# A change to a kernel

A Trainium2 kernel in raw Bass. Each change is traced through the code before it is run; then its result is given, and at the end why.

## The inputs

From the reference program:

~~~python
D_MODEL = 1024
BATCH = 1
SEQ = 2048
DEPTH = 1
DEC_BATCH = 8
DEC_SEQ = 8
PAST_LEN = 4096
PAGE_SIZE = 128
MIX_WIDTH = D_MODEL
ATT_HEADS = 8
ATT_KV_HEADS = 2
ATT_HEAD_DIM = 64
ATT_GROUP = ATT_HEADS // ATT_KV_HEADS
WINDOW = 128
ATT_BLOCK = WINDOW
ATT_SCALE = ATT_HEAD_DIM ** -0.5
ML_HEADS = 4
ML_V_DIM = 128
ML_QK_DIM = 64
ML_CHUNK = 64
ML_SCALE = ML_QK_DIM ** -0.5
D_FF = 2816
CONV_W = 3
EPS = 1e-6
ATT_Q_W = ATT_HEADS * ATT_HEAD_DIM
ATT_KV_W = ATT_KV_HEADS * ATT_HEAD_DIM
ML_QK_W = ML_HEADS * ML_QK_DIM
ML_V_W = ML_HEADS * ML_V_DIM
IN_WIDTH = ATT_Q_W + 2 * ATT_KV_W + 2 * ML_QK_W + 2 * ML_V_W + 2 * ML_HEADS
kernel_name = "hymba_swa_sink_mlstm_convffn_step"
_drawn_inputs = setup_inputs
def setup_inputs(seed: int = 0) -> dict:
    key = jax.random.key(seed)
    ks = jax.random.split(key, 24)
    f32 = jnp.float32
    nrm = lambda k, shape, s: jax.random.normal(k, shape, f32) * s
    b_gates = jnp.concatenate([
        nrm(ks[11], (DEPTH, ML_HEADS), 0.1),
        3.0 + nrm(ks[12], (DEPTH, ML_HEADS), 0.5)], axis=-1)
    return {
        "x_prompt": nrm(ks[0], (BATCH, SEQ, D_MODEL), 1.0),
        "x_sample": nrm(ks[1], (DEC_BATCH, DEC_SEQ, D_MODEL), 1.0),
        "cache_attn_k": nrm(ks[2], (DEPTH, DEC_BATCH, WINDOW, ATT_KV_HEADS, ATT_HEAD_DIM), 1.0),
        "cache_attn_v": nrm(ks[3], (DEPTH, DEC_BATCH, WINDOW, ATT_KV_HEADS, ATT_HEAD_DIM), 1.0),
        "state_mlstm_C": nrm(ks[4], (DEPTH, DEC_BATCH, ML_HEADS, ML_V_DIM, ML_QK_DIM), 0.1),
        "state_mlstm_n": nrm(ks[5], (DEPTH, DEC_BATCH, ML_HEADS, ML_QK_DIM), 0.1),
        "state_mlstm_m": nrm(ks[6], (DEPTH, DEC_BATCH, ML_HEADS), 1.0),
        "cache_ffn_conv": nrm(ks[7], (DEPTH, DEC_BATCH, CONV_W - 1, D_FF), 1.0),
        "norm_mix_w": 1.0 + nrm(ks[8], (DEPTH, D_MODEL), 0.02),
        "w_in": nrm(ks[9], (DEPTH, D_MODEL, IN_WIDTH), D_MODEL ** -0.5),
        "b_gates": b_gates,
        "q_norm_w": 1.0 + nrm(ks[13], (DEPTH, ATT_HEAD_DIM), 0.02),
        "k_norm_w": 1.0 + nrm(ks[14], (DEPTH, ATT_HEAD_DIM), 0.02),
        "sinks": nrm(ks[15], (DEPTH, ATT_HEADS), 0.5),
        "ml_norm_w": 1.0 + nrm(ks[16], (DEPTH, ML_V_W), 0.02),
        "w_out": nrm(ks[17], (DEPTH, MIX_WIDTH, D_MODEL), MIX_WIDTH ** -0.5),
        "norm_ffn_w": 1.0 + nrm(ks[18], (DEPTH, D_MODEL), 0.02),
        "w_ffn_in": nrm(ks[19], (DEPTH, D_MODEL, 2 * D_FF), D_MODEL ** -0.5),
        "conv_w": nrm(ks[20], (DEPTH, CONV_W, D_FF), CONV_W ** -0.5),
        "conv_b": nrm(ks[21], (DEPTH, D_FF), 0.02),
        "w_down": nrm(ks[22], (DEPTH, D_FF, D_MODEL), D_FF ** -0.5),
    }
def setup_inputs(seed=0):
    import zlib
    import numpy as np
    out = dict(_drawn_inputs(seed))
    spreads = {}
    factors = {'q_norm_w': 8.0,
     'k_norm_w': 2.9,
     'sinks': 64.0,
     'ml_norm_w': 6.984,
     'norm_ffn_w': 2.904,
     'conv_b': 5.636}
    for name, (base, spread) in spreads.items():
        noise = np.random.default_rng([zlib.crc32(name.encode()), seed]).standard_normal(out[name].shape)
        drawn = base * np.exp(spread * noise) if base else spread * noise
        out[name] = __import__('jax').numpy.asarray(drawn.astype(out[name].dtype))
    for name, factor in factors.items():
        out[name] = (out[name] * factor).astype(out[name].dtype)
    return out
~~~

## The kernel

This version passes the check below. Parts that the changes do not touch are left out, as marked.

~~~python
from contextlib import ExitStack
import concourse.bass as bass
from concourse import mybir
F32 = mybir.dt.float32
F32R = mybir.dt.float32r
ALU = mybir.AluOpType
ACT = mybir.ActivationFunctionType
AX = mybir.AxisListType.X
P = 128
D = 1024
KC = D // P
SEQ = 2048
NT = SEQ // P
SB, ST = 8, 8
NS = SB * ST
HQ, HKV, HD = 8, 2, 64
GQ = HQ // HKV
WIN = 128
MH, MQK, MV = 4, 64, 128
# ... lines 20 to 27 left out
ATT_W = HQ * HD + 2 * HKV * HD
QW = HQ * HD
KVW = HKV * HD
MLQ = MH * MQK
# ... lines 32 to 37 stand in the diff
    @property
    def n(self):
        return 2 * self.i + self.c
    @property
    def h(self):
        return self.i + self.c // 2
    def __add__(self, k):
        return Tile(self.i, self.c + k)
    def __sub__(self, k):
        return Tile(self.i, self.c - k)
def wait(eng, sem, value):
    if isinstance(value, int) and value <= 0:
        return
    eng.wait_ge(sem, value)
class Steps:
    def __init__(self, sem, per=1):
        self.sem, self.per = sem, per
    def mark(self, ins):
        ins.then_inc(self.sem, 1)
    def wait(self, eng, tile, step=None):
        step = self.per - 1 if step is None else step
        wait(eng, self.sem, self.per * tile.n + step + 1)
class Landed:
    def __init__(self, sems, per=1):
        self.sems, self.per = sems, per
    def mark(self, dma, tile):
        dma.then_inc(self.sems[tile.p], 16)
    def wait(self, eng, tile):
        wait(eng, self.sems[tile.p], 16 * self.per * (tile.h + 1))
def mm3(nc, out, a_hi, a_lo, b_hi, b_lo, first, last):
    nc.tensor.matmul(out, a_hi, b_hi, start=first, stop=False)
    nc.tensor.matmul(out, a_hi, b_lo, start=False, stop=False)
    return nc.tensor.matmul(out, a_lo, b_hi, start=False, stop=last)
class Stage:
    def __init__(self, nc, ctx, tag):
        self.nc, self.ctx, self.tag, self.sems = nc, ctx, tag, []
        ctx.callback(self.clear)
# ... lines 75 to 77 left out
    def sb(self, name, shape, dt=F32):
        return self.ctx.enter_context(self.nc.sbuf_tensor(f"{self.tag}_{name}", shape, dt))
    def twin(self, name, shape):
        at = (self.nc.sbuf_base + 31) // 32 * 32
        raw = self.sb(f"{name}_raw", shape)
        return raw, self.nc.alloc_sbuf_tensor_at(f"{self.tag}_{name}_lo", shape, F32R, offset=at)
    def sem(self, name):
        self.sems.append(self.nc.alloc_semaphore(name=f"{self.tag}_{name}"))
        return self.sems[-1]
    def steps(self, name, per=1):
        return Steps(self.sem(name), per)
    def landed(self, name, per=1):
        return Landed([self.sem(f"{name}0"), self.sem(f"{name}1")], per)
    def banks(self):
        return [self.ctx.enter_context(self.nc.psum_tensor(f"{self.tag}_bank{b}", [P, 512], F32)) for b in range(8)]
def tiles_loop(eng, step, first, last, peel=14):
# ... lines 94 to 100 left out
class Weight:
    def __init__(self, keep, name, width):
        self.width = width
        at = (keep.nc.sbuf_base + 31) // 32 * 32
        self.offset = at
        raw = keep.sb(f"{name}_raw", [P, KC * width])
        self.raw = raw[:, :].rearrange("p (c n) -> p c n", c=KC)
        self.lo_buf = keep.nc.alloc_sbuf_tensor_at(f"{keep.tag}_{name}_lo", [P, KC * width], F32R, offset=at)
        self.lo = self.lo_buf[:, :].rearrange("p (c n) -> p c n", c=KC)
        self.landed = [keep.sem(f"{name}_landed{n}") for n in range(KC // 2)]
    def load(self, sp, columns):
        self.loads = 2 * 16 * len(columns)
        for c in range(KC):
            at = 0
            for src in columns:
                n = src.shape[-1]
                sp.dma_start(self.raw[:, c, at:at + n], src[c * P:(c + 1) * P, :]).then_inc(self.landed[c // 2], 16)
                at += n
    def use(self, k, name):
        self.hi_buf = k.sb(f"{name}_hi", [P, KC * self.width], F32R)
        self.hi = self.hi_buf[:, :].rearrange("p (c n) -> p c n", c=KC)
        self.rounded, self.split = k.sem(f"{name}_rounded"), k.sem(f"{name}_split")
    def use_over(self, k, offset):
        self.hi_buf = k.nc.alloc_sbuf_tensor_at(f"{k.tag}_next_hi", [P, KC * self.width], F32R, offset=offset)
        self.hi = self.hi_buf[:, :].rearrange("p (c n) -> p c n", c=KC)
        self.hi_offset = offset
        self.rounded, self.split = k.sem("next_rounded"), k.sem("next_split")
    def round(self, nc, act, chunks=range(KC)):
        for c in chunks:
            act.wait_ge(self.landed[c // 2], self.loads)
            nc.scalar.activation(self.hi[:, c, :], self.raw[:, c, :], ACT.Copy).then_inc(self.rounded, 1)
    def subtract(self, nc, dve, chunks=range(KC)):
        for c in chunks:
# ... lines 134 to 139 stand in the diff
        built, landed = k.sem("built"), k.sem("landed")
        block = ctx.enter_context(nc.Block())
        @block.sync
        def _(sp):
# ... lines 144 to 150 left out
            ):
                sp.dma_start(dst[:, :], src).then_inc(landed, 16)
# ... lines 153 to 162 left out
        def _(pool):
# ... lines 164 to 188 left out
            select(C["sel_j"][:, :].rearrange("k (a j t) -> k a j t", j=GQ, t=ST), [[0, P // 32], [-1, GQ], [0, ST]], 0, 1, 1.0)
            select(C["mask_s8"][:, :], [[1, WIN + ST]], 0, -1, NEG, op=ALU.is_gt)
            select(C["mask_s8"][:, :], [[-1, WIN + ST]], WIN, 1, NEG, op=ALU.is_ge)
# ... lines 192 to 208 stand in the diff
        xvar = k.sb("xvar", [P, 1])
        xr = k.sb("xr", [P, 1])
        qss = k.sb("qss", [P, HQ + HKV])
        qvar = k.sb("qvar", [P, HQ + HKV])
        qr = k.sb("qr", [P, HQ + HKV])
        qu = k.sb("qu", [P, QW + KVW])
        qn = k.sb("qn", [P, QW])
        kn = k.sb("kn", [P, KVW])
# ... lines 217 to 232 left out
        ckT = k.sb("ckT", [P, SB, WIN + ST])
        vnew = k.sb("vnew", [ST, SB, KVW])
        qTs = k.sb("qTs", [P, SB, GQ * ST])
        mask_s = k.sb("mask_s", [P, WIN + ST])
        sink_s = k.sb("sink_s", [P, HKV])
        ss = k.sb("ss", [P, 4, WIN + ST])
# ... lines 239 to 245 stand in the diff
        x_square = k.steps("x_square")
        x_var = k.steps("x_var")
# ... lines 248 to 252 left out
        h_out = k.landed("h_out", 2)
        proj = k.steps("proj", 2)
        z_ready = k.steps("z_ready", 2)
# ... lines 256 to 260 left out
        qk_normed = k.steps("qk_normed", 2)
        v_kept = k.steps("v_kept")
        qk_turned = k.steps("qk_turned", 2)
        q_kept = k.steps("q_kept")
        k_kept = k.steps("k_kept")
# ... lines 266 to 274 left out
        o_ready = k.steps("o_ready")
        o_out = k.landed("o_out")
        k_out, v_out = k.sem("k_out"), k.sem("v_out")
        def rows(t):
            return NS if t.c == NT else P
        samp = Tile(0, NT)
# ... lines 281 to 292 stand in the diff
            def load_x(t):
                x_normed.wait(sp, t - 2)
                if t.c == NT:
                    x_in.mark(sp.dma_start(x[0:NS, t.p, :], ins["x_sample"].rearrange("b t d -> (b t) d")), t)
# ... lines 297 to 308 left out
            def store_o(t):
                o_ready.wait(sp, t)
# ... lines 311 to 313 left out
            sp.dma_start(ck[:, :, :], ins["cache_attn_k"][0].rearrange("b s k d -> s b (k d)")).then_inc(s_in, 16)
            sp.dma_start(cv[:, :, :], ins["cache_attn_v"][0].rearrange("b s k d -> s b (k d)")).then_inc(s_in, 16)
            for b_ in range(SB):
                for cache, out in ((ins["cache_attn_k"], outs["k_sample"]), (ins["cache_attn_v"], outs["v_sample"])):
                    sp.dma_start(out[0, b_, 0:WIN - ST].rearrange("s k d -> s (k d)"),
                                 cache[0, b_, ST:WIN].rearrange("s k d -> s (k d)")).then_inc(s_out, 16)
            store_h(Tile(0, 0))
            load_ahead(sp)
            def period(t):
                load_x(t + 2) if not (isinstance(t.c, int) and isinstance(t.i, int) and t.c + 2 > NT) else None
                store_h(t + 1)
# ... lines 325 to 330 stand in the diff
            v_kept.wait(sp, last)
            sp.dma_start(outs["v_prompt"][0, 0].rearrange("s k d -> s (k d)"), v[:, last.p, :]).then_inc(v_out, 16)
            z_ready.wait(sp, samp)
            vs = z[0:NS, samp.p, QW + KVW:ATT_W]
            for b_ in range(SB):
                rows_b = z[b_ * ST:(b_ + 1) * ST, samp.p, QW + KVW:ATT_W]
                sp.dma_start(vnew[:, b_, :], rows_b).then_inc(s_vnew, 16)
                sp.dma_start(outs["v_sample"][0, b_, WIN - ST:WIN].rearrange("s k d -> s (k d)"), rows_b).then_inc(s_out, 16)
# ... lines 339 to 348 stand in the diff
            h_out.wait(sp, samp - 1)
            o_out.wait(sp, last)
            o_out.wait(sp, last - 1)
        @block.tensor
        def _(pe):
            def turn_h(t):
                r = rows(t)
                x_normed.wait(pe, t)
                for b in range(2):
                    if b == 0:
                        q_kept.wait(pe, t - 2)
                    elif not (isinstance(t.i, int) and t.c < 2):
                        z_ready.wait(pe, t - 1, 0)
# ... lines 362 to 366 left out
            def project(t, g):
                r = rows(t)
                lo, hi = ((0, QW), (QW, ATT_W))[g]
                if g == 0:
                    h_split.wait(pe, t)
                z_ready.wait(pe, t - 1, g)
                for c in range(KC):
                    if isinstance(t.i, int) and t.c == 0 and g == 0:
                        pe.wait_ge(w.split, c + 1)
                    a = slice(c * P, c * P + r)
                    ins_ = mm3(nc, bank[g][0:r, 0:hi - lo], h_hi[:, t.p, a], h_lo[:, t.p, a],
                               w.hi[:, c, lo:hi], w.lo[:, c, lo:hi], c == 0, c == KC - 1)
                proj.mark(ins_)
            def turn_p(t, first=False):
                for b in range(4):
                    s_exp.wait(pe, t, b // 2)
                    for hh in range(2):
                        h = 2 * b + hh
                        for part in ((1,) if first else (0, 1)):
                            at = hh * 256 + part * P
                            ins_ = nc.tensor.transpose(bank[4 + b][:, at:at + P],
                                                       s[:, h * 256 + part * P:h * 256 + (part + 1) * P], C["ident"][:, :])
                    p_turned.mark(ins_)
# ... lines 390 to 394 left out
                    ins_ = nc.tensor.transpose(bank[2][:, j * P:j * P + r], qn[0:r, j * P:(j + 1) * P], C["ident"][0:r, 0:r])
                qk_turned.mark(ins_)
                o_ready.wait(pe, t - 2)
                qk_turned.mark(nc.tensor.transpose(bank[3][:, 0:r], kn[0:r, :], C["ident"][0:r, 0:r]))
            def values(t, first=False):
# ... lines 400 to 403 left out
                for h in range(HQ):
                    kv = h // GQ
# ... lines 406 to 433 left out
            def period(t):
                static = isinstance(t.i, int)
# ... lines 436 to 442 left out
                if not (static and t.c == 0):
                    values(t - 1, first=static and t.c == 1)
# ... lines 445 to 468 stand in the diff
                part = slice(kv * HD, (kv + 1) * HD)
                for b4 in range(4):
# ... lines 471 to 482 stand in the diff
            for g in range(4):
                kv, bq = g // 2, g % 2
                for b4 in range(4):
                    b_ = bq * 4 + b4
                    out = bank[3][b4 * 32:(b4 + 1) * 32, g * HD:(g + 1) * HD]
                    nc.tensor.matmul(out, psT[:, g, b4 * 32:(b4 + 1) * 32], cv[:, b_, kv * HD:(kv + 1) * HD], start=True, stop=False)
# ... lines 489 to 494 stand in the diff
                r = rows(t)
                x_in.wait(act, t)
# ... lines 497 to 499 left out
            def round_h(t):
                r = rows(t)
                h_out.wait(act, t - 2)
                proj.wait(act, t - 2)
# ... lines 504 to 508 left out
            def keep_z(t, g):
                r = rows(t)
                lo, hi = ((0, QW), (QW, ATT_W))[g]
                proj.wait(act, t, g)
                if g == 0:
                    z_scaled.wait(act, t - 2)
                else:
                    v_kept.wait(act, t - 2)
                z_ready.mark(nc.scalar.activation(z[0:r, t.p, lo:hi], bank[g][0:r, 0:hi - lo], ACT.Copy))
# ... lines 518 to 532 left out
            def keep_p(t, first=False):
                for b in range(2):
                    p_turned.wait(act, t, b)
                    pv.wait(act, t - 1)
                    parts = slice(1, 2) if first else slice(0, 2)
                    dst = pT[:, b * 512:(b + 1) * 512].rearrange("p (h a r) -> p h a r", h=2, a=2)[:, :, parts, :]
                    src = bank[4 + b][:, :].rearrange("p (h a r) -> p h a r", h=2, a=2)[:, :, parts, :]
                    p_kept_a.mark(nc.scalar.activation(dst, src, ACT.Copy))
# ... lines 541 to 547 left out
            def period(t):
                static = isinstance(t.i, int)
                ahead = not (static and t.c + 2 > NT)
# ... lines 551 to 559 left out
                else:
                    next_w.round(nc, act, range(3))
# ... lines 562 to 581 stand in the diff
                r = rows(t)
                x_square.wait(dve, t)
# ... lines 584 to 591 left out
            def split_h(t):
                r = rows(t)
                for b in range(2):
                    h_rounded.wait(dve, t, b)
                    src = h_bank[b][:, :].rearrange("p (c r) -> p c r", c=4)[:, :, 0:r]
                    hi = h_hi[:, t.p, b * 512:(b + 1) * 512].rearrange("p (c r) -> p c r", c=4)[:, :, 0:r]
# ... lines 598 to 619 left out
            def keep_p(t, first=False):
                for b in range(2, 4):
                    p_turned.wait(dve, t, b)
                    pv.wait(dve, t - 1)
                    parts = slice(1, 2) if first else slice(0, 2)
                    dst = pT[:, b * 512:(b + 1) * 512].rearrange("p (h a r) -> p h a r", h=2, a=2)[:, :, parts, :]
                    src = bank[4 + b][:, :].rearrange("p (h a r) -> p h a r", h=2, a=2)[:, :, parts, :]
                    p_kept_v.mark(nc.vector.tensor_copy(dst, src))
# ... lines 628 to 658 left out
            def denominators(t):
                s_exp.wait(dve, t)
# ... lines 661 to 666 stand in the diff
                norm_x(Tile(0, t0))
            split_h(Tile(0, 0))
# ... lines 669 to 673 left out
            def period(t):
                static = isinstance(t.i, int)
                ahead = not (static and t.c + 2 > NT)
# ... lines 677 to 681 left out
                if not (static and t.c == 0):
                    keep_p(t - 1, first=static and t.c == 1)
                if ahead:
                    split_h(t + 2)
# ... lines 686 to 711 stand in the diff
                src = bank[4 + g // 2][:, (g % 2) * 256:(g % 2) * 256 + WIN + ST]
# ... lines 713 to 715 left out
            nc.vector.reduce_max(stat[:, 0, :], ss[:, :, :], axis=AX).then_inc(s_dve, 1)
            dve.wait_ge(s_dve, 2)
            sink_g = sink_s[:, :].unsqueeze(2).broadcast_to([P, HKV, 2])
            four = lambda a: a.rearrange("p (k b) -> p k b", k=HKV)
            nc.vector.tensor_tensor(four(stat[:, 1, :]), four(stat[:, 0, :]), sink_g, ALU.max).then_inc(s_dve, 1)
# ... lines 721 to 736 stand in the diff
                                    stat[:, 7, :].unsqueeze(2).broadcast_to([P, 4, HD]), ALU.mult).then_inc(s_os, 1)
        @block.gpsimd
        def _(pool):
# ... lines 740 to 744 left out
            def keep_v(t):
                r = rows(t)
                z_ready.wait(pool, t, 1)
                pv.wait(pool, t - 1)
                v_kept.mark(nc.gpsimd.tensor_tensor(v[0:r, t.p, :], z[0:r, t.p, QW + KVW:ATT_W], C["ones"][0:r, 0:KVW], ALU.mult))
            def square_z(t):
                r = rows(t)
                z_ready.wait(pool, t, 1)
# ... lines 753 to 760 left out
            def weigh_qk(t):
                r = rows(t)
                z_scaled.wait(pool, t)
                qk_turned.wait(pool, t - 1)
                qk_normed.mark(nc.gpsimd.tensor_tensor(
                    qn[0:r, :].rearrange("p (j k d) -> p k j d", k=HKV, d=HD),
# ... lines 767 to 773 stand in the diff
            square_z(Tile(0, 0))
            rstd_z(Tile(0, 0))
            weigh_qk(Tile(0, 0))
            def period(t):
                static = isinstance(t.i, int)
                if not (static and t.c + 2 > NT):
                    rstd_x(t + 2)
                square_z(t + 1)
                rstd_z(t + 1)
# ... lines 783 to 803 stand in the diff
        fg = k.sb("fg", [MH, P])
        nab = k.sb("nab", [MH, P])
# ... lines 806 to 828 left out
        h1 = k.sb("h1", [P, MLV])
        eo = k.sb("eo", [P, MLV])
# ... lines 831 to 839 stand in the diff
        rows_a = k.steps("rows_a", 5)
        mid = k.steps("mid", 3)
# ... lines 842 to 860 left out
        o_ready = k.steps("o_ready")
# ... lines 862 to 866 left out
        samp = Tile(0, NT)
        last = Tile(0, NT - 1)
# ... lines 869 to 888 left out
        def need(eng, name, n=1):
            eng.wait_ge(ev[name], n)
        block = ctx.enter_context(nc.Block())
        @block.sync
        def _(sp):
            def load_h(t):
                proj.wait(sp, t - 2)
                dst = hh[:, t.p, :, :].bitcast(F32)
                if t.c == NT:
                    cut = lambda x_: x_.rearrange("p a (c r) -> p (a c) r", r=P)[:, :, 0:NS]
                    h_in.mark(sp.dma_start(cut(dst), cut(h_dram[NT])), t)
                else:
                    h_in.mark(sp.dma_start(dst, h_dram[bass.ds(t.n, 1)].rearrange("a p b n -> (a p) b n")), t)
            def store_o(t):
# ... lines 903 to 914 stand in the diff
                if not (isinstance(t.i, int) and t.c < 1):
                    store_o(t - 1)
# ... lines 917 to 920 left out
            for j in range(2):
                for hd in range(2):
                    sp.dma_start(outs["C_prompt"][0, 0, 2 * j + hd], Cp[:, j * P + hd * MQK:j * P + (hd + 1) * MQK]).then_inc(prompt_out, 16)
# ... lines 924 to 926 left out
            with nc.allow_non_contiguous_dma(reason="four stabilisers"):
                sp.dma_start(outs["m_prompt"][0, 0, :].rearrange("(h a) -> h a", a=1), m[:, last.p, P - 1:P]).then_inc(prompt_out, 16)
# ... lines 929 to 933 left out
            sp.dma_start(outs["n_sample"][0].rearrange("b h d -> b (h d)"), nn[:, :]).then_inc(ev["out"], 16)
            for hd in range(MH):
                need(sp, "Cn", hd + 1)
                sp.dma_start(outs["C_sample"][0, :, hd].rearrange("b v d -> v b d"), Cn[:, hd]).then_inc(ev["out"], 16)
            need(sp, "joined")
            o_ready.wait(sp, samp)
# ... lines 940 to 945 stand in the diff
        def _(pe):
            def project(t, g):
                r = rows(t)
                if g == 0:
                    h_in.wait(pe, t)
                z_ready.wait(pe, t - 1 if g < 2 else t, (g - 2) % G)
                for c in range(KC):
                    at = slice(c * P, c * P + r)
                    ins_ = mm3(nc, bank[g % 2][0:r, 0:GW], hh[:, t.p, 0, at], hh[:, t.p, 1, at],
                               w.hi[:, c, g * GW:(g + 1) * GW], w.lo[:, c, g * GW:(g + 1) * GW], c == 0, c == KC - 1)
                proj.mark(ins_)
            def turn(t):
                r = rows(t)
                z_ready.wait(pe, t, 1)
                joined.wait(pe, t - 1)
                for n in range(4):
                    ins_ = nc.tensor.transpose(bank[2][:, n * P:n * P + r], z[0:r, t.p, QM + n * P:QM + (n + 1) * P], C["ident"][0:r, 0:r])
                turned.mark(ins_)
                for n in range(2):
                    ins_ = nc.tensor.transpose(bank[3][0:MH, n * P:n * P + r], z[0:r, t.p, n * MH:(n + 1) * MH], C["ident"][0:r, 0:r])
# ... lines 966 to 984 left out
                    ins_ = nc.tensor.transpose(bank[7][:, n * MH:(n + 1) * MH], R[:, n, :], C["ident"][0:MH, 0:MH])
                mid.mark(ins_)
            def sums(t):
# ... lines 988 to 1000 left out
                capped.wait(pe, t)
                for j in range(2):
# ... lines 1003 to 1010 stand in the diff
                project(t + 1, 1)
                project(t + 1, 2)
# ... lines 1013 to 1019 left out
                    nc.tensor.transpose(bank[4][:, (2 * j + hd) * P:(2 * j + hd + 1) * P], CT[:, j, hd * MVE:hd * MVE + MV], C["ident"][:, :])\
# ... lines 1021 to 1023 left out
            z_ready.wait(pe, samp)
            for q in range(4):
                num_kept.wait(pe, last)
                for n in range(4):
                    b_, j = (4 * q + n) // 2, (4 * q + n) % 2
# ... lines 1029 to 1032 left out
                ins_ = nc.tensor.transpose(bank[7][:, j * SB:(j + 1) * SB], n0[:, j * P:(j + 1) * P], C["ident"][0:SB, 0:SB])
# ... lines 1034 to 1049 left out
                nc.tensor.transpose(bank[7][0:NS, n * MH:(n + 1) * MH], R[:, n, 0:NS], C["ident"][0:MH, 0:MH])
# ... lines 1051 to 1053 left out
            sig(nc.tensor.transpose(bank[7][0:SB, 16 + MH * SB:16 + MH * SB + MH], sc, C["ident"][0:MH, 0:MH]), "mid")
# ... lines 1055 to 1075 left out
                ins_ = nc.tensor.transpose(bank[5][0:NS, hd * P:(hd + 1) * P], iT[:, hd, :], C["ident"][:, :])
# ... lines 1077 to 1085 left out
        def _(act):
            def keep_z(t, g):
                r = rows(t)
                proj.wait(act, t, g)
                if g == 0:
                    turned.wait(act, t - 2)
                    vx_kept.wait(act, t - 2)
                    kw_done.wait(act, t - 2)
                    o_exp.wait(act, t - 2)
                z_ready.mark(nc.scalar.activation(z[0:r, t.p, g * GW:(g + 1) * GW], bank[g % 2][0:r, 0:GW], ACT.Copy))
# ... lines 1096 to 1119 left out
            def exp_o(t):
                r = rows(t)
                z_ready.wait(act, t)
                o_sig.wait(act, t - 1, 0)
                o_exp.mark(nc.scalar.activation(eo[0:r, :], z[0:r, t.p, OM:ML_W], ACT.Exp, scale=-1.0))
            def keep_num(t):
                summed.wait(act, t, 0)
# ... lines 1127 to 1134 stand in the diff
                forget(t)
                keep_z(t + 1, 1)
# ... lines 1137 to 1195 left out
                rows_v.mark(nc.vector.tensor_scalar(dsc[:, :], C["ident"][0:MH, 0:MH], R[:, 1, P - 1:P], None, ALU.mult))
# ... lines 1197 to 1416 left out
class Position(Tile):
    def __init__(self, n):
        super().__init__(0, n)
# ... lines 1420 to 1437 left out
class Group:
    def __init__(self, index, base, prompt, samples, item):
        self.index, self.base, self.pn, self.sample = index, base, prompt, samples > 0
        self.TG = prompt + samples
        self.H = self.TG // 2
        self.ntile = (self.TG + P - 1) // P
        self.items = [(j, g) for j in range(self.ntile) for g in range(2)]
        self.NI = len(self.items)
        self.item = item
# ... lines 1447 to 1465 left out
def late(nc, ident, mhalf, ins, outs, o_dram, x1_dram, h2_dram, conv_cols, halo):
# ... lines 1467 to 1474 left out
    with ExitStack() as ctx:
# ... lines 1476 to 1481 left out
        def put(name, at, shape, dt=F32):
# ... lines 1483 to 1519 left out
        bank = k.banks()
# ... lines 1521 to 1528 left out
        proj, x_added = k.steps("proj", 2), k.steps("x_added", 2)
        x_square, x_var, x_rstd, x_normed = (k.steps(n) for n in ("x_square", "x_var", "x_rstd", "x_normed"))
        h_turned, h_kept = k.steps("h_turned", 2), k.steps("h_kept", 2)
        x1_out, h_out = k.landed("x1_out"), k.sem("h_out")
# ... lines 1533 to 1567 left out
        FIRST, LAST = (groups[0], 0), (groups[-1], NP - 1)
# ... lines 1569 to 1572 left out
        def a_slot(buf, slot, G, shift=0):
# ... lines 1574 to 1591 left out
        def b_piece(u, q):
            raw, lo, hi = b_raw[u], b_lo[u], b_hi[u]
# ... lines 1594 to 1615 left out
        def kept_parts(p, b):
# ... lines 1617 to 1620 left out
            for half in range(2):
                lo, hi = max(at_, half * G.H), min(end_, (half + 1) * G.H)
# ... lines 1623 to 1628 left out
        def _(sp):
# ... lines 1630 to 1714 left out
            for G in groups:
# ... lines 1716 to 1724 left out
                H = groups[G.index + 1]
# ... lines 1726 to 1768 left out
            def project(p, g):
                o_split.wait(pe, p)
                x_added.wait(pe, p - 1, g)
                for c in range(KC):
                    if p.c == 0 and g == 0:
                        pe.wait_ge(w_ready, c + 1)
                    a = slice(c * P, c * P + p.rows)
                    n = slice(g * 512, (g + 1) * 512)
                    ins_ = mm3(nc, bank[g][0:p.rows, :], o_hi[p.p][:, a], o_lo[p.p][:, a], w_hi[:, c, n], w_lo[:, c, n], c == 0, c == KC - 1)
                proj.mark(ins_)
# ... lines 1779 to 1871 left out
        def _(act):
# ... lines 1873 to 1901 left out
            def round_b(r, u, q):
# ... lines 1903 to 1908 left out
                raw, _, hi = b_piece(u, q)
                nc.scalar.activation(hi, raw, ACT.Copy).then_inc(b_rounded, 1)
            def round_d(r, x):
                w_din(act, r, 15)
                raw, hi, _ = d_parts(r)
# ... lines 1914 to 1921 left out
            def round_act_last(q, x):
                lo, hi = pieces(LAST)[q]
# ... lines 1924 to 2020 left out
        def _(dve):
# ... lines 2022 to 2057 left out
            def split_b(r, u, q):
# ... lines 2059 to 2062 left out
                raw, lo, hi = b_piece(u, q)
                nc.vector.tensor_tensor(lo, raw, hi.bitcast(F32), ALU.subtract).then_inc(b_split, 1)
            def split_d(r, x):
                w_drnd(dve, r, x)
                raw, hi, lo = d_parts(r)
                nc.vector.tensor_tensor(lo[:, d_half(x)], raw[:, d_half(x)], hi[:, d_half(x)].bitcast(F32), ALU.subtract).then_inc(d_split, 1)
            def split_act(r, x, q=0):
                lo, hi = pieces(r)[q]
# ... lines 2071 to 2162 left out
            def turn_over(G):
                H = groups[G.index + 1]
# ... lines 2165 to 2293 left out
def constant_buffers(nc, ctx):
    def sb(name, shape):
        return ctx.enter_context(nc.sbuf_tensor(name, shape, F32))
# ... lines 2297 to 2303 left out
def trunk_step(nc, ins, outs, h_dram, o_dram, x1_dram, h2_dram):
    rows = SB * (CW - 1)
    with ExitStack() as outer:
        def kept(name, shape):
            return outer.enter_context(nc.sbuf_tensor(name, shape, F32))
        ident = kept("ident", [P, P])
        mhalf = kept("mhalf", [P, HQ + HKV])
        with ExitStack() as inner:
# ... lines 2312 to 2326 stand in the diff
_INS = ["x_prompt", "x_sample", "cache_attn_k", "cache_attn_v", "state_mlstm_C", "state_mlstm_n", "state_mlstm_m",
        "cache_ffn_conv", "norm_mix_w", "w_in", "b_gates", "q_norm_w", "k_norm_w", "sinks", "ml_norm_w", "w_out",
# ... lines 2329 to 2336 left out
def kernel(**inputs):
# ... lines 2338 to 2349 left out
    h_dram = nc.dram_tensor("h_parts", (NT + 1, P, 2, D), F32, kind="Internal").ap()
    o_dram = nc.dram_tensor("mixed", (SEQ + NS, D), F32, kind="Internal").ap()
# ... lines 2352 to 2356 left out
~~~

## The check

Each version is built for the chip and then run in the instruction-level simulator with its race detector on. The run must end, and the outputs must be finite and agree with the reference within bounds. A version can fail by a data race, a semaphore race, a deadlock, NaN or inf, wrong values, a read of memory that it has not written, or a refusal by the build. The simulator fills memory that was never written with NaN and refuses most reads of bytes that still belong to an earlier tile.

## Change 1, to the kernel above

~~~diff
--- before.py
+++ after.py
@@ -32,6 +32,8 @@
 MLV = MH * MV
 ML_W = 2 * MH + 2 * MLQ + 2 * MLV
 IN_W = ATT_W + ML_W
+ML_G = 4
+ML_GW = ML_W // ML_G
 class Tile:
     def __init__(self, i, c):
         self.i, self.c, self.p = i, c, c % 2
@@ -134,6 +136,45 @@
             dve.wait_ge(self.rounded, c + 1)
             nc.vector.tensor_tensor(self.lo[:, c, :], self.raw[:, c, :], self.hi[:, c, :].bitcast(F32),
                                     ALU.subtract).then_inc(self.split, 1)
+class MlstmStart:
+    def __init__(self, ahead):
+        self.w = Weight(ahead, "ml_w", ML_W)
+        self.h_in = ahead.landed("ml_h_in")
+        self.proj = ahead.steps("ml_proj", ML_G)
+        self.z_ready = ahead.steps("ml_z_ready", ML_G)
+        self.os = ahead.sb("os", [P, 4, HD])
+        self.os_out = ahead.sem("os_out")
+    def use_over(self, k, w_offset, h_offset, x_offset):
+        self.w.use_over(k, w_offset)
+        self.h_offset, self.z_offset = h_offset, x_offset
+        self.hh = k.nc.alloc_sbuf_tensor_at("att_next_hh", [P, 2, 2, D], F32R, offset=h_offset)
+        self.z = k.nc.alloc_sbuf_tensor_at("att_next_z", [P, 2, ML_W], F32, offset=x_offset)
+    def load_h(self, sp, h_dram, t):
+        self.h_in.mark(sp.dma_start(self.hh[:, t.p, :, :].bitcast(F32), h_dram[bass.ds(t.n, 1)].rearrange("a p b n -> (a p) b n")), t)
+    def project(self, nc, pe, bank, g):
+        t = Tile(0, 0)
+        if g == 0:
+            self.h_in.wait(pe, t)
+        if g >= 2:
+            self.z_ready.wait(pe, t, g - 2)
+        for c in range(KC):
+            if g == 0:
+                pe.wait_ge(self.w.split, c + 1)
+            at, n = slice(c * P, (c + 1) * P), slice(g * ML_GW, (g + 1) * ML_GW)
+            ins_ = mm3(nc, bank[g % 2][:, 0:ML_GW], self.hh[:, 0, 0, at], self.hh[:, 0, 1, at],
+                       self.w.hi[:, c, n], self.w.lo[:, c, n], c == 0, c == KC - 1)
+        self.proj.mark(ins_)
+    def keep_z(self, nc, act, bank, g):
+        t = Tile(0, 0)
+        self.proj.wait(act, t, g)
+        self.z_ready.mark(nc.scalar.activation(self.z[:, 0, g * ML_GW:(g + 1) * ML_GW], bank[g % 2][:, 0:ML_GW], ACT.Copy))
+def store_os(sp, o_dram, start):
+    for kv in range(HKV):
+        for bq in range(2):
+            for b4 in range(4):
+                tok = SEQ + (bq * 4 + b4) * ST
+                sp.dma_start(o_dram[tok:tok + ST, kv * GQ * HD:(kv + 1) * GQ * HD].rearrange("t (j d) -> j t d", j=GQ),
+                             start.os[b4 * 32:(b4 + 1) * 32, 2 * kv + bq, :]).then_inc(start.os_out, 16)
 def constants(nc, C, ins, load_ahead):
     with ExitStack() as ctx:
         k = Stage(nc, ctx, "const")
@@ -192,17 +233,20 @@
             select(C["blk"][:, :], [[-ST, SB]], 0, 1, 0.0, op=ALU.is_ge, in_=C["ones"][0:NS, 0:SB])
             select(C["blk"][:, :], [[ST, SB]], ST - 1, -1, 0.0, op=ALU.is_ge)
             pool.wait_ge(built, count[0])
-def attention(nc, C, ins, outs, h_dram, o_dram, w, next_w, load_ahead):
+def attention(nc, C, ins, outs, h_dram, o_dram, w, start, load_ahead):
     with ExitStack() as ctx:
         k = Stage(nc, ctx, "att")
+        next_w = start.w
         w.use(k, "w")
         k.sb("w_rest", [P, KC * (next_w.width - 2 * w.width)])
-        next_w.use_over(k, w.offset)
+        h_offset = (nc.sbuf_base + 31) // 32 * 32
+        h_hi = k.sb("h_hi", [P, 2, D], F32R)
+        h_lo = k.sb("h_lo", [P, 2, D], F32R)
+        x_offset = (nc.sbuf_base + 31) // 32 * 32
         x = k.sb("x", [P, 2, D])
         square = k.sb("square", [P, D])
         hn = k.sb("hn", [P, D])
-        h_hi = k.sb("h_hi", [P, 2, D], F32R)
-        h_lo = k.sb("h_lo", [P, 2, D], F32R)
+        start.use_over(k, w.offset, h_offset, x_offset)
         z = k.sb("z", [P, 2, ATT_W])
         zz = k.sb("zz", [P, QW + KVW])
         xss = k.sb("xss", [P, 2])
@@ -239,7 +283,8 @@
         stat = k.sb("stat", [P, 8, 4])
         psT = k.sb("psT", [P, 4, P])
         psnT = k.sb("psnT", [ST, 4, P])
-        os_ = k.sb("os", [P, 4, HD])
+        os_ = start.os
+        kn_s = k.sb("kn_s", [NS, KVW])
         bank = k.banks()
         h_bank = (bank[2], bank[0])
         x_in = k.landed("x_in")
@@ -281,12 +326,8 @@
         s_in, sT_done, s_mask, s_keep, s_score, s_dve, s_act, s_turn, s_pv, s_os = (
             k.sem(n) for n in ("s_in", "s_turned", "s_mask", "s_keep", "s_score", "s_dve", "s_act", "s_turn", "s_pv", "s_os"))
         s_vnew, s_out = k.sem("s_vnew"), k.sem("s_out")
-        def store_os(eng, kv):
-            for bq in range(2):
-                for b4 in range(4):
-                    tok = SEQ + (bq * 4 + b4) * ST
-                    eng.dma_start(o_dram[tok:tok + ST, kv * GQ * HD:(kv + 1) * GQ * HD].rearrange("t (j d) -> j t d", j=GQ),
-                                  os_[b4 * 32:(b4 + 1) * 32, 2 * kv + bq, :]).then_inc(s_out, 16)
+        def key_rows(t):
+            return kn_s if t.c == NT else kn
         block = ctx.enter_context(nc.Block())
         @block.sync
         def _(sp):
@@ -325,6 +366,11 @@
                 if not (isinstance(t.i, int) and t.c < 2):
                     store_o(t - 2)
             tiles_loop(sp, period, 0, NT)
+            proj.wait(sp, samp)
+            h_out.wait(sp, samp)
+            h_out.wait(sp, samp - 1)
+            start.load_h(sp, h_dram, Tile(0, 0))
+            start.load_h(sp, h_dram, Tile(0, 1))
             store_o(Tile(0, NT - 2))
             store_o(Tile(0, NT - 1))
             last = Tile(0, NT - 1)
@@ -339,10 +385,8 @@
             qk_normed.wait(sp, samp)
             for b_ in range(SB):
                 sp.dma_start(outs["k_sample"][0, b_, WIN - ST:WIN].rearrange("s k d -> s (k d)"),
-                             kn[b_ * ST:(b_ + 1) * ST, :]).then_inc(s_out, 16)
-            sp.wait_ge(s_os, 1)
-            store_os(sp, 0)
-            sp.wait_ge(s_out, 16 * (2 * SB + 2 * SB + 4 * 4))
+                             kn_s[b_ * ST:(b_ + 1) * ST, :]).then_inc(s_out, 16)
+            sp.wait_ge(s_out, 16 * (2 * SB + 2 * SB))
             sp.wait_ge(k_out, 16)
             sp.wait_ge(v_out, 16)
             h_out.wait(sp, samp)
@@ -445,24 +489,26 @@
                 scores(t, first=static and t.c == 0)
             tiles_loop(pe, period, 0, NT)
             last = Tile(0, NT - 1)
-            turn_p(last)
-            qk_normed.wait(pe, samp)
-            o_ready.wait(pe, last - 1)
-            for j in range(GQ):
-                ins_ = nc.tensor.transpose(bank[2][:, j * P:j * P + NS], qn[0:NS, j * P:(j + 1) * P], C["ident"][0:NS, 0:NS])
-            qk_turned.mark(ins_)
-            qk_turned.mark(nc.tensor.transpose(bank[3][:, 0:NS], kn[0:NS, :], C["ident"][0:NS, 0:NS]))
-            values(last)
             pe.wait_ge(s_in, 32)
             for b in range(2):
                 z_ready.wait(pe, samp, b)
                 for c in range(4):
                     ins_ = nc.tensor.transpose(bank[b][:, c * P:(c + 1) * P], ck[:, b * 4 + c, :], C["ident"][:, :])
                 ins_.then_inc(sT_done, 1)
+            qk_normed.wait(pe, samp)
+            o_ready.wait(pe, last - 1)
+            for j in range(GQ):
+                ins_ = nc.tensor.transpose(bank[2][:, j * P:j * P + NS], qn[0:NS, j * P:(j + 1) * P], C["ident"][0:NS, 0:NS])
+            qk_turned.mark(ins_)
+            qk_turned.mark(nc.tensor.transpose(bank[3][:, 0:NS], kn_s[:, :], C["ident"][0:NS, 0:NS]))
+            turn_p(last)
+            values(last)
             p_kept_v.wait(pe, last)
             nc.tensor.matmul(bank[7][:, 0:WIN + ST], C["sel_t"][:, :], C["mask_s8"][:, :], start=True, stop=True)
             nc.tensor.matmul(bank[7][:, 256:256 + HKV], C["sel_j"][:, :], C["sink_rows"][:, :], start=True, stop=True).then_inc(s_mask, 1)
             pe.wait_ge(s_keep, 5)
+            pe.wait_ge(s_act, 1)
+            k_kept.wait(pe, samp)
             p_kept_a.wait(pe, last)
             for g in range(4):
                 kv, bq = g // 2, g % 2
@@ -471,12 +517,15 @@
                     ins_ = nc.tensor.matmul(bank[4 + kv][b4 * 32:(b4 + 1) * 32, bq * 256:bq * 256 + WIN + ST],
                                             qTs[part, bq * 4 + b4, :], ckT[part, bq * 4 + b4, :], start=True, stop=True)
             ins_.then_inc(s_score, 1)
+            start.project(nc, pe, bank, 0)
+            start.project(nc, pe, bank, 1)
             pe.wait_ge(s_act, 6)
             pe.wait_ge(s_keep, 7)
             for g in range(4):
                 nc.tensor.transpose(bank[6][:, g * P:(g + 1) * P], ss[:, g, 0:WIN], C["ident"][:, :])
                 ins_ = nc.tensor.transpose(bank[7][0:ST, g * P:(g + 1) * P], ss[:, g, WIN:WIN + ST], C["ident"][:, :])
             ins_.then_inc(s_turn, 1)
+            start.project(nc, pe, bank, 2)
             pe.wait_ge(s_dve, 9)
             pe.wait_ge(s_vnew, 16 * SB)
             o_ready.wait(pe, last)
@@ -489,6 +538,7 @@
                     ins_ = nc.tensor.matmul(out, psnT[:, g, b4 * 32:(b4 + 1) * 32], vnew[:, b_, kv * HD:(kv + 1) * HD],
                                             start=False, stop=True)
             ins_.then_inc(s_pv, 1)
+            start.project(nc, pe, bank, 3)
         @block.scalar
         def _(act):
             def square_x(t):
@@ -562,20 +612,20 @@
                 exps(t)
             tiles_loop(act, period, 0, NT)
             last = Tile(0, NT - 1)
-            keep_p(last)
             qk_turned.wait(act, samp, 0)
             src = bank[2][:, :].rearrange("p (j r) -> p j r", j=GQ)[:, :, 0:NS].rearrange("p j (b t) -> p b j t", t=ST)
             for b_ in range(SB):
                 ins_ = nc.scalar.activation(qTs[:, b_, :].rearrange("p (j t) -> p j t", j=GQ), src[:, b_], ACT.Copy)
             ins_.then_inc(s_act, 1)
+            keep_p(last)
             next_w.round(nc, act, range(3, KC))
             act.wait_ge(s_dve, 5)
             for g in range(4):
                 nc.scalar.activation(ss[:, g, :], ss[:, g, :], ACT.Exp, bias=stat[:, 2, g:g + 1],
                                      accum_out=stat[:, 4, g:g + 1]).then_inc(s_act, 1)
             nc.scalar.activation(stat[:, 5, :], stat[:, 3, :], ACT.Exp).then_inc(s_act, 1)
-            act.wait_ge(s_os, 1)
-            store_os(act, 1)
+            for g in range(ML_G):
+                start.keep_z(nc, act, bank, g)
         @block.vector
         def _(dve):
             def var_x(t):
@@ -661,6 +711,14 @@
                 s_den.mark(nc.vector.tensor_tensor(den[:, :], ssum[:, :], esink[:, :], ALU.add))
                 s_den.wait(dve, t, 0)
                 s_den.mark(nc.vector.reciprocal(rden[:, :], den[:, :]))
+            def keep_cache():
+                nc.vector.memset(stat[:, 0, :], 0.0).then_inc(s_keep, 1)
+                nc.vector.memset(stat[:, 1, :], 0.0).then_inc(s_keep, 1)
+                nc.vector.memset(stat[:, 6, :], 0.0).then_inc(s_keep, 1)
+                for b in range(2):
+                    dve.wait_ge(sT_done, b + 1)
+                    nc.vector.tensor_copy(ckT[:, b * 4:(b + 1) * 4, 0:WIN], bank[b][:, :].rearrange("p (b s) -> p b s", b=4)).then_inc(s_keep, 1)
+                next_w.subtract(nc, dve, range(1))
             w.subtract(nc, dve)
             for t0 in range(2):
                 var_x(Tile(0, t0))
@@ -686,26 +744,20 @@
                 if not (static and t.c == 0):
                     keep_o(t - 1)
                 softmax_stats(t, first=static and t.c == 0)
+                if static and t.c == NT - 1:
+                    keep_cache()
                 denominators(t)
             tiles_loop(dve, period, 0, NT)
             last = Tile(0, NT - 1)
-            keep_p(last)
             qk_turned.wait(dve, samp, 1)
             k_kept.mark(nc.vector.tensor_copy(ckT[:, :, WIN:WIN + ST], bank[3][:, 0:NS].rearrange("p (b t) -> p b t", t=ST)))
-            next_w.subtract(nc, dve, range(1))
+            keep_p(last)
+            next_w.subtract(nc, dve, range(1, 2))
             keep_o(last)
-            k_kept.wait(dve, samp)
-            dve.wait_ge(s_act, 1)
-            nc.vector.memset(stat[:, 0, :], 0.0).then_inc(s_keep, 1)
-            nc.vector.memset(stat[:, 1, :], 0.0).then_inc(s_keep, 1)
-            nc.vector.memset(stat[:, 6, :], 0.0).then_inc(s_keep, 1)
-            for b in range(2):
-                dve.wait_ge(sT_done, b + 1)
-                nc.vector.tensor_copy(ckT[:, b * 4:(b + 1) * 4, 0:WIN], bank[b][:, :].rearrange("p (b s) -> p b s", b=4)).then_inc(s_keep, 1)
             dve.wait_ge(s_mask, 1)
             nc.vector.tensor_copy(mask_s[:, :], bank[7][:, 0:WIN + ST]).then_inc(s_keep, 1)
             nc.vector.tensor_copy(sink_s[:, :], bank[7][:, 256:256 + HKV]).then_inc(s_keep, 1)
-            next_w.subtract(nc, dve, range(1, 3))
+            next_w.subtract(nc, dve, range(2, 3))
             dve.wait_ge(s_score, 1)
             dve.wait_ge(s_keep, 7)
             for g in range(4):
@@ -721,16 +773,14 @@
             dve.wait_ge(s_dve, 3)
             nc.vector.tensor_scalar(stat[:, 2, :], stat[:, 1, :], -1.0, None, ALU.mult).then_inc(s_dve, 1)
             nc.vector.tensor_tensor(four(stat[:, 3, :]), sink_g, four(stat[:, 1, :]), ALU.subtract).then_inc(s_dve, 1)
-            next_w.subtract(nc, dve, range(3, 5))
+            next_w.subtract(nc, dve, range(3, KC))
             dve.wait_ge(s_act, 6)
             nc.vector.tensor_tensor(stat[:, 6, :], stat[:, 4, :], stat[:, 5, :], ALU.add).then_inc(s_dve, 1)
             dve.wait_ge(s_dve, 6)
             nc.vector.reciprocal(stat[:, 7, :], stat[:, 6, :]).then_inc(s_dve, 1)
-            next_w.subtract(nc, dve, range(5, 6))
             dve.wait_ge(s_turn, 1)
             nc.vector.tensor_copy(psT[:, :, :], bank[6][:, :].rearrange("p (g r) -> p g r", g=4)).then_inc(s_dve, 1)
             nc.vector.tensor_copy(psnT[:, :, :], bank[7][0:ST, :].rearrange("p (g r) -> p g r", g=4)).then_inc(s_dve, 1)
-            next_w.subtract(nc, dve, range(6, KC))
             dve.wait_ge(s_pv, 1)
             dve.wait_ge(s_dve, 9)
             nc.vector.tensor_tensor(os_[:, :, :], bank[3][:, 0:4 * HD].rearrange("p (g d) -> p g d", g=4),
@@ -767,7 +817,7 @@
                     qu[0:r, 0:QW].rearrange("p (k j d) -> p k j d", k=HKV, d=HD),
                     C["q_norm"][0:r, :].unsqueeze(1).unsqueeze(1).broadcast_to([r, HKV, GQ, HD]), ALU.mult))
                 qk_normed.mark(nc.gpsimd.tensor_tensor(
-                    kn[0:r, :].rearrange("p (h d) -> p h d", d=HD), qu[0:r, QW:QW + KVW].rearrange("p (h d) -> p h d", d=HD),
+                    key_rows(t)[0:r, :].rearrange("p (h d) -> p h d", d=HD), qu[0:r, QW:QW + KVW].rearrange("p (h d) -> p h d", d=HD),
                     C["k_norm"][0:r, :].unsqueeze(1).broadcast_to([r, HKV, HD]), ALU.mult))
             rstd_x(Tile(0, 0))
             rstd_x(Tile(0, 1))
@@ -783,21 +833,23 @@
                 if static and t.c == NT - 1:
                     qk_turned.wait(pool, t)
                     pool.dma_start(outs["k_prompt"][0, 0].rearrange("s k d -> s (k d)"), kn[:, :]).then_inc(k_out, 16)
-                    pool.wait_ge(k_out, 16)
                 weigh_qk(t + 1)
                 keep_v(t)
             tiles_loop(pool, period, 0, NT)
-def mlstm(nc, C, ins, outs, h_dram, o_dram, w):
+def mlstm(nc, C, ins, outs, h_dram, o_dram, start):
     QM, KM, VM, OM = 2 * MH, 2 * MH + MLQ, 2 * MH + 2 * MLQ, 2 * MH + 2 * MLQ + MLV
-    G = 4
-    GW = ML_W // G
+    G, GW = ML_G, ML_GW
     slot = [(h % 2) * 2 + h // 2 for h in range(MH)]
     with ExitStack() as ctx:
         k = Stage(nc, ctx, "ml")
+        w = start.w
         assert (nc.sbuf_base + 31) // 32 * 32 == w.hi_offset
         k.sb("w_hi", [P, KC * w.width])
-        hh = k.sb("hh", [P, 2, 2, D], F32R)
-        z = k.sb("z", [P, 2, ML_W])
+        assert (nc.sbuf_base + 31) // 32 * 32 == start.h_offset
+        k.sb("hh", [P, 2, 2, D], F32R)
+        assert (nc.sbuf_base + 31) // 32 * 32 == start.z_offset
+        k.sb("z", [P, 2, ML_W])
+        hh, z = start.hh, start.z
         q_T = k.sb("q_T", [P, 2 * P])
         k_T = k.sb("k_T", [P, 2 * P])
         ig = k.sb("ig", [MH, P])
@@ -831,9 +883,7 @@
         sg = k.sb("sg", [P, MLV])
         o = k.sb("o", [P, 2, MLV])
         bank = k.banks()
-        h_in = k.landed("h_in")
-        proj = k.steps("proj", G)
-        z_ready = k.steps("z_ready", G)
+        h_in, proj, z_ready = start.h_in, start.proj, start.z_ready
         turned = k.steps("turned", 2)
         qk_kept = k.steps("qk_kept", 2)
         rows_v = k.steps("rows_v", 9)
@@ -903,12 +953,11 @@
                 o_ready.wait(sp, t)
                 r = rows(t)
                 o_out.mark(sp.dma_start(o_dram[bass.ds(t.n * P, r), QW:QW + MLV], o[0:r, t.p, :]), t)
-            load_h(Tile(0, 0))
-            load_h(Tile(0, 1))
             sp.dma_start(C0[:, :, :], ins["state_mlstm_C"][0].rearrange("b h v d -> v (b h) d")).then_inc(ev["state_in"], 16)
             sp.dma_start(n0[:, :], ins["state_mlstm_n"][0].rearrange("b h d -> b (h d)")).then_inc(ev["state_in"], 16)
             with nc.allow_non_contiguous_dma(reason="32 stabilisers"):
                 sp.dma_start(m0[:, :], ins["state_mlstm_m"][0].rearrange("b h -> h b")).then_inc(ev["state_in"], 16)
+            store_os(sp, o_dram, start)
             def period(t):
                 if not (isinstance(t.i, int) and t.c + 2 > NT):
                     load_h(t + 2)
@@ -940,6 +989,7 @@
             sp.dma_start(o_dram[SEQ:SEQ + NS, QW:QW + MLV], o[0:NS, 0, :]).then_inc(ev["out"], 16)
             sp.wait_ge(prompt_out, 16 * 9)
             need(sp, "out", 16 * 7)
+            sp.wait_ge(start.os_out, 16 * 16)
             o_out.wait(sp, last)
             o_out.wait(sp, last - 1)
         @block.tensor
@@ -1003,8 +1053,6 @@
                     ins_ = nc.tensor.matmul(bank[(4, 7)[j]][:, 0:2 * MVE], kw[:, j * P:(j + 1) * P],
                                             vx[:, 2 * j:2 * j + 2, :].rearrange("s h v -> s (h v)"), start=True, stop=True)
                 summed.mark(ins_)
-            for g in range(G):
-                project(Tile(0, 0), g)
             def period(t):
                 project(t + 1, 0)
                 turn(t)
@@ -1127,8 +1175,6 @@
                 h_done.wait(act, t - 1)
                 for j in range(2):
                     num_kept.mark(nc.scalar.activation(num[:, j * 2 * MVE:(j + 1) * 2 * MVE], bank[5 + j][:, 0:2 * MVE], ACT.Copy))
-            for g in range(G):
-                keep_z(Tile(0, 0), g)
             def period(t):
                 keep_z(t + 1, 0)
                 keep_qk(t)
@@ -2312,15 +2358,15 @@
             C = constant_buffers(nc, inner)
             C["ident"], C["mhalf"] = ident, mhalf
             ahead = Stage(nc, inner, "ahead")
-            ml_w = Weight(ahead, "ml_w", ML_W)
+            start = MlstmStart(ahead)
             w_in = ins["w_in"][0]
             def load_ml_w(sp):
-                ml_w.load(sp, [w_in[:, IN_W - 2 * MH:IN_W], w_in[:, ATT_W:IN_W - 2 * MH]])
+                start.w.load(sp, [w_in[:, IN_W - 2 * MH:IN_W], w_in[:, ATT_W:IN_W - 2 * MH]])
             with ExitStack() as first_ctx:
                 att_w = Weight(Stage(nc, first_ctx, "first"), "att_w", ATT_W)
                 constants(nc, C, ins, lambda sp: att_w.load(sp, [ins["w_in"][0][:, 0:ATT_W]]))
-                attention(nc, C, ins, outs, h_dram, o_dram, att_w, ml_w, load_ml_w)
-            mlstm(nc, C, ins, outs, h_dram, o_dram, ml_w)
+                attention(nc, C, ins, outs, h_dram, o_dram, att_w, start, load_ml_w)
+            mlstm(nc, C, ins, outs, h_dram, o_dram, start)
         conv_cols = kept("conv_cols", [P, FC * (rows + CW + 1)])
         halo = kept("halo", [P, FC * (CW - 1)])
         late(nc, ident, mhalf, ins, outs, o_dram, x1_dram, h2_dram, conv_cols, halo)
~~~

### Trace

1. The diff, in order.
 - `ML_G`, `ML_GW`: 1544/4 = 386.
 - `MlstmStart`: mlstm weight, `h_in`, `proj`, `z_ready`, `os`, `os_out` in stage `ahead`; overlays `hh`, `z`; `project` and `keep_z` on banks 0 and 1. `store_os` becomes global.
 - `attention`: `h_hi`, `h_lo` moved ahead of `x`; `use_over` later; `kn_s` added; `os_` aliased.
 - SP: loads h tiles 0 and 1 early; `k_sample` from `kn_s`; `s_out` total lowered.
 - PE tail: cache transposes first, then sample q/k, then `turn_p(last)`, `values(last)`; four projections interleaved.
 - ACT tail: qTs copy before `keep_p(last)`; `keep_z` x4 replaces `store_os`.
 - DVE: `keep_cache` in period 15; k copy before `keep_p(last)`; subtract ranges shifted.
 - Pool: `key_rows`; the `k_out` wait dropped.
 - `mlstm`: shared buffers and semaphores, first tile removed, `store_os` and `os_out` wait added.

2. Do the overlays fit? `w` raw and hi take 8*768*4 = 24576 bytes each, `w_rest` 8*8*4 = 256, sum 49408 = 8*1544*4, the next hi. All are multiples of 32, so `h_offset` sits right after. `hh` is 2*2*1024*4 = 16384 = `h_hi` + `h_lo`. `z` is 2*1544*4 = 12352, below `x`+`square`+`hn` = 16384. In `mlstm`, `first_ctx` is gone, so the base returns to `w.offset`: w_hi, hh, z land on the three asserted offsets. `os` (1024 bytes) lies in `ahead`, below `w.offset` in both.

3. May the DMA overwrite `h_hi`/`h_lo`? Slot 0 of `hh` is all of `h_hi`, slot 1 all of `h_lo`. SP waits `proj.wait(sp, samp)` (2*16+2 = 34), so every matmul read is done and, through `h_split`, the DVE reads too. `h_out.wait(sp, samp)` is 16*2*9 = 288 on semaphore 0, all even stores; `samp - 1` is 16*2*8 = 256 on semaphore 1. That also orders the reads of `h_dram` tiles 0 and 1 after their writes. Full counts are awaited, which is what the Trainium skill's DMA page requires.

4. Does SP stall the loop by waiting before `store_o(14)` and `store_o(15)`? `store_o(13)` was issued in period 15, so output slots for 14 and 15 can free. Projection of tile 16 belongs to PE period 15 and needs split_h(16), done in DVE period 14. The sp wait ends.

5. Is ml `z` slot 0 written over live `x`? It covers bytes 0 to 6175, inside the 8192 of `x`. ACT writes after `start.proj`; PE got there after `turn_h(samp)` waited `x_normed`, so the last read and load of `x` are ordered before.

6. Can `keep_cache` deadlock? DVE in period 15 waits `sT_done` 1 and 2, which PE issues after its loop. PE needs `s_in` 32 and `z_ready(samp, b)`. ACT's `keep_z(samp)` waits `proj(samp)`, `z_scaled(14)`, `v_kept(14)`. PE's period 15 needs keep_o(13), q/k of tile 15, all issued before `keep_cache`. Only `denominators(15)` follows it, and the printed consumer of that result is keep_o(last). `next_w.subtract(range(1))` needs `rounded` 1, from ACT's period-15 `round(range(3))`; `exps(15)` depends on softmax_stats(15), already issued. No cycle shows, although ACT's lines 551 to 559 are left out.

7. Banks 0 and 1: ck transposes wait `z_ready(samp, b)`, so ACT's read is over. DVE copies them, bringing `s_keep` to 3+2 = 5. PE waits `s_keep` 5 before the projections write these banks. Project 2 waits z_ready 1, project 3 waits 2. Each output is 386 fp32, within one bank.

8. Banks 2 and 3 with the new order: sample q/k transposes no longer follow `turn_p(last)`. Was its `s_exp(last)` wait needed for bank 2? PE's own scores(15) read the kept q and k of tile 15, so those copies precede. `o_ready.wait(pe, last - 1)` frees bank 3. Then `values(last)` may overwrite bank 3 while DVE reads kT: its wait lines are left out. In the former order DVE marked `p_kept_v(last)` before the k copy; now the k copy comes first, so any wait on keep_p also covers it. The reorder tightens this.

9. Tail consistency: DVE waits `qk_turned(samp,1)` before `keep_p(last)`, ACT waits step 0 before its own; PE marks both before `turn_p(last)`. Scores now wait `s_act` 1, `k_kept(samp)` and `s_keep` 5 directly, replacing the removed DVE waits, so qTs and both parts of ckT are complete.

10. Projection 0 waits `w.split` 1 to 8. DVE chunks: 0, 1, 2, then 3 to 7 after the `s_dve` 5 operations, before `s_act` 6. These need `s_score`, incremented ahead of projection 0, and ACT's `round(3, KC)`, which precedes its `s_dve` 5 wait. PE waits `s_act` 6 only afterwards. No cycle; split counts rise in chunk order.

11. `kn_s` is [64,128]. Pool writes it for t.c == 16 (period 15 calls `weigh_qk(t + 1)`), PE and SP read after `qk_normed(samp)`. The `k_out` DMA reads `kn`, which nothing writes again, and SP waits `k_out` 16. `s_out`: 16 cache + 8 v + 8 k = 32 = 2*8+2*8.

12. `os_` is written by DVE's last instruction with `s_os`, which nothing waits on any more; SP reads it in the next Block. Is that ordered? What stands between is the end of the attention Block; an all-engine barrier is made of drain and wait on each engine, and a drain waits for the engine to go idle, as the Trainium skill's PSUM page says. The former mlstm PE likewise read `w.lo` without waiting `split`, although there `s_os` also closed DVE's stream. The Block's exit code is not printed, so this is the residual risk, along with the clear of `s_os`.

13. `mlstm` resumption: `proj` and `z_ready` stand at 4, as if its own first tile had run. project(1,0) waits z_ready 3 and `h_in` of slot 1. load_h(2) waits proj 4 before overwriting slot 0. These semaphores live in `ahead`, so the attention clear does not touch them. `os_out` gets 16 DMAs, 256, waited as 16*16 before the Block ends, ahead of `late`.

14. Space: `kn_s` adds 512 bytes per partition in attention, `os` 1024 in mlstm; the totals cannot be formed. Five semaphores move or are added, a small growth.

15. No certain fault was met. The riskiest accesses are the early load over `h_hi`/`h_lo`, closed by `proj.wait(sp, samp)` and the two `h_out` waits, and the read of `start.os` across the Block boundary, closed by the barrier that ends the Block. The forecast is a pass.

Verdict before the run: it passes the check (chance of passing: 77 in 100).

### Result

The version passed the check. It also gave the right result on a Trainium2 chip.

## Why change 1 passed

A near version read memory that it had not written, or went out of bounds:

~~~text
RuntimeError: Attempt to read data for sbuf tensor ml_hh (id: 78) accessed memory that's potentially conflicting with
  - att_next_hh_168 (line 150, 
~~~

From that version to this one:

~~~diff
--- before.py
+++ after.py
@@ -847,7 +847,8 @@
         k.sb("w_hi", [P, KC * w.width])
         assert (nc.sbuf_base + 31) // 32 * 32 == start.h_offset
-        hh = k.sb("hh", [P, 2, 2, D], F32R)
+        k.sb("hh", [P, 2, 2, D], F32R)
         assert (nc.sbuf_base + 31) // 32 * 32 == start.z_offset
-        z = k.sb("z", [P, 2, ML_W])
+        k.sb("z", [P, 2, ML_W])
+        hh, z = start.hh, start.z
         q_T = k.sb("q_T", [P, 2 * P])
         k_T = k.sb("k_T", [P, 2 * P])
~~~

The change fills the mlstm buffers while `attention` still runs: `start.load_h` writes `self.hh` and `start.keep_z` writes `self.z`, both tensors placed with `alloc_sbuf_tensor_at` under the names `att_next_hh` and `att_next_z`. Tile 0 of `hh` is consumed by `start.project` inside `attention`; `mlstm` first reads tile 1 of `hh` and tile 0 of `z`, and must do so through those same tensors. The line that does so is `hh, z = start.hh, start.z`; the bare `k.sb("hh", ...)` and `k.sb("z", ...)` only reserve the space, and the asserts on `start.h_offset` and `start.z_offset` hold the addresses equal.

The near version keeps the asserts but binds `hh = k.sb("hh", ...)` and `z = k.sb("z", ...)`. The addresses agree, yet the tensor is a new one. The message shows the result: a read of `ml_hh` touches memory "potentially conflicting with" `att_next_hh_168`, because the bytes were last written under the other name. The stop names `ml_hh`; the same fault on `z` is likely, not run past the first stop.

The rule comes from the check's text and the message: most reads of bytes that still belong to an earlier tile are refused, whatever the address arithmetic says. On a chip the same bytes would be read; that version was not run there.

The trace in hindsight. The forecast was right, but the near version's fault was barely tested. Step 2 proves that "w_hi, hh, z land on the three asserted offsets", which holds equally in the failing version; no step quotes `hh, z = start.hh, start.z` or asks under which tensor name `mlstm` reads what `attention` left in `hh` and `z`. Step 15 names other riskiest accesses. Recounted sizes (49408, 16384, 12352) and counts (34, 288, 256) hold; Steps 6 and 8 leaned on left-out lines, and step 12 on unprinted Block exit code; the passing run settles these doubts for the simulator only, and the chip gave the right result.

To carry over. When a buffer is filled early in one stage and read in a later stage at the same offset, check that the reader uses the very tensor object that was written; most reads under a second name at an equal address, of bytes last written under the first, are refused by this simulator.
